# A change to a kernel

A Trainium2 kernel in Tile. Each change is traced through the code before it is run; then its result is given, and at the end why.

## The inputs

From the reference program:

~~~python
D_MODEL = 1024
BATCH = 1
SEQ = 1024
DEPTH = 2
GRID_W = 64
CTX_LEN = 256
HEAD_DIM = 64
ROPE_THETA = 10000.0
EPS = 1e-6
ATTN_SCALE = HEAD_DIM ** -0.5
Q_BLOCK = 128
ATT_WIDTH = D_MODEL // 2
ATT_HEADS = ATT_WIDTH // HEAD_DIM
ATT_KV_HEADS = ATT_HEADS // 4
ATT_GROUP = ATT_HEADS // ATT_KV_HEADS
ATT_KV_WIDTH = ATT_KV_HEADS * HEAD_DIM
POOL_WINDOWS = (2, 4, 8, 16)
POOL_WIDTH = D_MODEL // 4
POOL_GROUP_DIM = POOL_WIDTH // len(POOL_WINDOWS)
NA_WIDTH = D_MODEL // 4
NA_HEADS = NA_WIDTH // HEAD_DIM
NA_KH_MAX = 8
NA_KW = 16
MIX_WIDTH = ATT_WIDTH + POOL_WIDTH + NA_WIDTH
IN_SPLITS = (ATT_WIDTH, ATT_KV_WIDTH, ATT_KV_WIDTH, ATT_WIDTH,
             POOL_WIDTH, POOL_WIDTH,
             NA_WIDTH, NA_WIDTH, NA_WIDTH, NA_WIDTH)
IN_OFFSETS = tuple(int(o) for o in np.cumsum((0,) + IN_SPLITS))
IN_WIDTH = IN_OFFSETS[-1]
SPLIT_POINTS = IN_OFFSETS[1:-1]
kernel_name = "hybrid_parallel_heads_diffusion_block"
_drawn_inputs = setup_inputs
def setup_inputs(seed: int = 0) -> dict:
    key = jax.random.key(seed)
    ks = jax.random.split(key, 16)
    f32 = jnp.float32
    n = lambda k, shape: jax.random.normal(k, shape, f32)
    return {
        "x": n(ks[0], (BATCH, SEQ, D_MODEL)),
        "c": n(ks[1], (BATCH, D_MODEL)),
        "ctx": n(ks[2], (BATCH, CTX_LEN, D_MODEL)),
        "c_ctx": n(ks[3], (D_MODEL,)),
        "norm_gain": 1.0 + 0.02 * n(ks[4], (DEPTH, D_MODEL)),
        "w_mod": 0.5 * D_MODEL ** -0.5 * n(ks[5], (DEPTH, D_MODEL, 3 * D_MODEL)),
        "b_mod": 0.02 * n(ks[6], (DEPTH, 3 * D_MODEL)),
        "w_in": D_MODEL ** -0.5 * n(ks[7], (DEPTH, D_MODEL, IN_WIDTH)),
        "att_q_gain": 1.0 + 0.02 * n(ks[8], (DEPTH, HEAD_DIM)),
        "att_k_gain": 1.0 + 0.02 * n(ks[9], (DEPTH, HEAD_DIM)),
        "pool_w": POOL_GROUP_DIM ** -0.5 * n(ks[10], (DEPTH, len(POOL_WINDOWS), POOL_GROUP_DIM, POOL_GROUP_DIM)),
        "pool_scale": 1.0 + 0.02 * n(ks[11], (DEPTH, POOL_WIDTH)),
        "na_q_gain": 1.0 + 0.02 * n(ks[12], (DEPTH, HEAD_DIM)),
        "na_k_gain": 1.0 + 0.02 * n(ks[13], (DEPTH, HEAD_DIM)),
        "na_rpb": 0.1 * n(ks[14], (DEPTH, NA_HEADS, 2 * NA_KH_MAX - 1, 2 * NA_KW - 1)),
        "w_out": MIX_WIDTH ** -0.5 * n(ks[15], (DEPTH, MIX_WIDTH, D_MODEL)),
    }
def setup_inputs(seed=0):
    import zlib
    import numpy as np
    out = dict(_drawn_inputs(seed))
    spreads = {}
    factors = {'ctx': 5.203,
     'norm_gain': 8.0,
     'b_mod': 4.77,
     'att_q_gain': 8.0,
     'att_k_gain': 8.0,
     'pool_scale': 8.0,
     'na_q_gain': 8.0,
     'na_k_gain': 8.0,
     'na_rpb': 28.187}
    for name, (base, spread) in spreads.items():
        noise = np.random.default_rng([zlib.crc32(name.encode()), seed]).standard_normal(out[name].shape)
        drawn = base * np.exp(spread * noise) if base else spread * noise
        out[name] = __import__('jax').numpy.asarray(drawn.astype(out[name].dtype))
    for name, factor in factors.items():
        out[name] = (out[name] * factor).astype(out[name].dtype)
    return out
~~~

## The kernel

This version passes the check below. Parts that the changes do not touch are left out, as marked.

~~~python
from contextlib import ExitStack
import concourse.bass as bass
import concourse.tile as tile
from concourse import mybir
from concourse._compat import with_exitstack
F32 = mybir.dt.float32
F32R = mybir.dt.float32r
BF16 = mybir.dt.bfloat16
AF = mybir.ActivationFunctionType
ALU = mybir.AluOpType
AX = mybir.AxisListType
PSUM = bass.MemoryType.PSUM
DRAM = bass.MemoryType.DRAM
P = 128
D = 1024
SEQ = 1024
CTX = 256
NT = SEQ + CTX
DEPTH = 2
KT = D // P
NTL = SEQ // P
NTT = NT // P
HD = 64
EPS = 1e-6
FAR = 1e30
PB = 7
QB = 6
GA_AHEAD = 8
C_AQ, C_AK, C_AG, C_BZ, C_NQ, C_NV, C_NG = 0, 512, 768, 1280, 1792, 2304, 2560
POOL_W = (2, 4, 8, 16)
RPB_PAD = 64
RPB_H = 15 * 31
RPB_S = 2 * RPB_PAD + DEPTH * 4 * RPB_H
def na_keys(j):
    if j < 2:
        return 0, 4, 6 - 2 * j
    if j < 6:
        return j - 2, 5, None
    return 4, 4, 14 - 2 * j
class _Env:
    pass
class _Lag:
    def __init__(self):
        self.q = []
    def later(self, k, fn):
        self.q.append((k, fn))
    def tick(self):
        due = [fn for k, fn in self.q if k <= 0]
        self.q = [(k - 1, fn) for k, fn in self.q if k > 0]
        for fn in due:
            fn()
    def flush(self):
        while self.q:
            self.tick()
@with_exitstack
def hybrid_block_kernel(
    ctx: ExitStack,
    tc: tile.TileContext,
    x, c, ctx_in, c_ctx, norm_gain, w_mod, b_mod, w_in, att_q_gain, att_k_gain,
    pool_w, pool_scale, na_q_gain, na_k_gain, na_rpb, w_out,
    k_ident, k_cos, k_sin, k_mask, k_edge, k_sel,
    out,
):
    nc = tc.nc
    PE, ACT, DVE, POOL, SP = nc.tensor, nc.scalar, nc.vector, nc.gpsimd, nc.sync
    def pool(name, bufs=1, space=None, side=None):
        kw = {}
        if space is not None:
            kw["space"] = space
        if space is not DRAM:
            kw["reuse_waits"] = "tile"
        if side is not None:
            kw["side"] = side
        return tc.tile_pool(name=name, bufs=bufs, **kw)
# ... lines 75 to 80 left out
    ps_b = [pss.tile([P, 512], F32, name=f"ps_b{i}") for i in range(3)]
    ps_c = pss.tile([P, 512], F32, name="ps_c")
    wide = _Env()
    wide.n, wide.b = 0, 0
    wide.px = ctx.enter_context(ExitStack())
    def use_banks(kind):
        wide.px.close()
        wp_ = wide.px.enter_context(pool(f"psw{wide.b}_{wide.n}", 1, PSUM))
        n, w = (4, 512) if kind == "one" else (2, 1024)
        wide.t = [wp_.tile([P, w], F32, name=f"ps_w{i}") for i in range(n)]
    def ps_wide(name):
        wide.n += 1
        return wide.t[wide.n % len(wide.t)]
    ps_pair = ps_bank = ps_wide
    def ps_one(name):
        wide.b += 1
        return ps_b[wide.b % 3]
    def ps_acc(name):
        return ps_c
    def dt_(shape, name, dt=F32):
        return dram.tile(shape, dt, name=name)
    modd = [dt_([2, 3 * D], f"modd{l}") for l in range(DEPTH)]
    rpbd = dt_([64, RPB_S], "rpbd")
    xs = dt_([NTT, P, D], "xs")
    qad = dt_([4, 2, P, NT], "qad")
    kad = dt_([1, 2, P, NT], "kad")
    qnd = dt_([2, 2, P, NT], "qnd")
    knd = dt_([2, 2, P, NT], "knd")
    agd = dt_([4, P, SEQ], "agd")
    agc = dt_([2, P, 512], "agc")
    ngd = dt_([NTT, P, 256], "ngd")
    upd = dt_([2, P, NT], "upd")
    ident = const.tile([P, P], F32, name="ident")
    SP.dma_start(out=ident, in_=k_ident)
    ones = const.tile([P, 64], F32, name="ones")
    DVE.memset(ones, 1.0)
    onec = const.tile([P, 1], F32, name="onec")
    DVE.memset(onec, 1.0)
    cmask = const.tile([P, 64], F32, name="cmask")
    SP.dma_start(out=cmask, in_=k_mask)
    edge = const.tile([P, 2, 16], F32, name="edge")
    gcol = const.tile([P, 4, DEPTH], F32, name="gcol")
    def load_gains():
        for i, g in enumerate((na_k_gain, att_k_gain, att_q_gain, na_q_gain)):
            for hf in range(2):
                SP.dma_start(out=gcol[hf * 64:(hf + 1) * 64, i, :], in_=g.rearrange("l d -> d l"))
        for i, v in ((2, 0.125), (3, -0.125)):
            DVE.tensor_scalar(out=gcol[:, i], in0=gcol[:, i], scalar1=v, scalar2=None, op0=ALU.mult)
    hh = const.tile([P, KT, NT], F32R, name="hh")
    hl = const.tile([P, KT, NT], F32R, name="hl")
    cvec = const.tile([P, KT, 2], F32, name="cvec")
    acol = const.tile([P, DEPTH, 2, KT], F32, name="acol")
    bcol = const.tile([P, DEPTH, 2, KT], F32, name="bcol")
    nbcol = const.tile([P, DEPTH, 2, KT], F32, name="nbcol")
    def rsqrt(v, n, tag):
        t = small.tile([P, n], F32, tag=tag + "t", name="rs_t")
        y = small.tile([P, n], F32, tag=tag + "y", name="rs_y")
        a = small.tile([P, n], F32, tag=tag + "a", name="rs_a")
        ACT.activation(out=t, in_=v, func=AF.Ln)
        ACT.activation(out=y, in_=t, func=AF.Exp, scale=-0.5)
        DVE.tensor_tensor(out=a, in0=y, in1=y, op=ALU.mult)
        DVE.scalar_tensor_tensor(out=a, in0=a, scalar=-0.5, in1=v, op0=ALU.mult, op1=ALU.mult)
        DVE.scalar_tensor_tensor(out=y, in0=a, scalar=1.5, in1=y, op0=ALU.add, op1=ALU.mult)
        return y
    def sigmoid(dst, src):
        ACT.activation(out=dst, in_=src, func=AF.Exp, scale=-1.0)
        ACT.activation(out=dst, in_=dst, func=AF.Ln, bias=onec)
        ACT.activation(out=dst, in_=dst, func=AF.Exp, scale=-1.0)
    def mod_part(l, c0, wpool, wbufs):
        st = _Env()
        def step(k):
            if k == 0:
                st.b = wpool.tile([P, 256], F32, name="bmod")
                for n in range(4):
                    SP.dma_start(out=st.b[32 * n:32 * n + 2],
                                 in_=b_mod[l, c0 + n * 256:c0 + (n + 1) * 256].unsqueeze(0).to_broadcast([2, 256]))
                st.ps = ps_acc("ps_mod")
            t = wpool.tile([P, D], F32, name="wmod", bufs=wbufs)
            SP.dma_start(out=t, in_=w_mod[l, k * P:(k + 1) * P, c0:c0 + D])
# ... lines 160 to 162 left out
            if k == KT - 1:
                m = wpool.tile([P, 256], F32, name="msb")
                for n in range(4):
                    r = slice(32 * n, 32 * n + 2)
                    DVE.tensor_tensor(out=m[r], in0=st.ps[r, 0:256], in1=st.b[r], op=ALU.add)
                    SP.dma_start(out=modd[l][:, c0 + n * 256:c0 + (n + 1) * 256], in_=m[r])
        return [lambda k=k: step(k) for k in range(KT)]
    def mod_cols(l):
        g = small.tile([P, KT], F32, tag="gcol", name="gcol")
        SP.dma_start(out=g, in_=norm_gain[l].rearrange("(k p) -> p k", p=P))
        for v in range(2):
            SP.dma_start(out=bcol[:, l, v, :], in_=modd[l][v, 0:D].rearrange("(k p) -> p k", p=P))
            s = small.tile([P, KT], F32, tag="scol", name="scol")
            SP.dma_start(out=s, in_=modd[l][v, D:2 * D].rearrange("(k p) -> p k", p=P))
            DVE.scalar_tensor_tensor(out=acol[:, l, v, :], in0=s, scalar=1.0, in1=g, op0=ALU.add, op1=ALU.mult)
            DVE.tensor_scalar(out=nbcol[:, l, v, :], in0=bcol[:, l, v, :], scalar1=-1.0, scalar2=None, op0=ALU.mult)
    def rows3(t):
        return t.rearrange("p (k c) -> p k c", c=P)
    def h_norm(n, hp=None):
        ss = small.tile([P, 4], F32, tag="lnss", name="lnss")
        xts, outs = [], []
        def add(xt):
            o = rows3(hp.tile([P, D], F32, name="xn", bufs=4)) if hp else hl[:, :, NTL * P:(NTL + 1) * P]
            i = len(xts)
            xts.append(xt)
            outs.append(o if hp else xt)
            ACT.activation(out=o, in_=xt, func=AF.Square, accum_out=ss[:, i:i + 1])
        def done():
            vv = small.tile([P, 4], F32, tag="lnv", name="lnv")
            DVE.tensor_scalar(out=vv[:, :n], in0=ss[:, :n], scalar1=1.0 / D, scalar2=EPS, op0=ALU.mult, op1=ALU.add)
            y = rsqrt(vv[:, :n], n, "ln")
            for i, xt in enumerate(xts):
                DVE.tensor_scalar(out=outs[i], in0=xt, scalar1=y[:, i:i + 1], scalar2=None, op0=ALU.mult)
            return outs
        return add, done
    def h_norm_all(xts):
        add, done = h_norm(len(xts))
        for xt in xts:
            add(xt)
        return done()
    def h_steps(l, t0, xns, hp, tname="htmp"):
        n = len(xns)
        v = 0 if t0 < NTL else 1
        w = n * P
        def step(k):
            ps = ps_one("ps_ht")
            for i in range(n):
                PE.transpose(ps[:, i * P:(i + 1) * P], xns[i][:, k, :], ident)
            a, b, nb = acol[:, l, v, k:k + 1], bcol[:, l, v, k:k + 1], nbcol[:, l, v, k:k + 1]
            dst = hh[:, k, t0 * P:t0 * P + w]
            ACT.activation(out=dst, in_=ps[:, :w], func=AF.Identity, scale=a, bias=b)
            tmp = hp.tile([P, 512], F32, name=tname, bufs=2)
            POOL.tensor_scalar(out=tmp[:, :w], in0=dst.bitcast(F32), scalar1=1.0, scalar2=nb, op0=ALU.mult, op1=ALU.add)
            DVE.scalar_tensor_tensor(out=hl[:, k, t0 * P:t0 * P + w], in0=ps[:, :w], scalar=a, in1=tmp[:, :w],
                                     op0=ALU.mult, op1=ALU.subtract)
        return [lambda k=k: step(k) for k in range(KT)]
    def x_rows(t):
        return x[0, t * P:(t + 1) * P, :] if t < NTL else ctx_in[0, (t - NTL) * P:(t - NTL + 1) * P, :]
    def split_w(pair, raw, cols):
        ACT.activation(out=pair[0][:, cols], in_=raw, func=AF.Copy)
        DVE.tensor_tensor(out=pair[1][:, cols], in0=raw, in1=pair[0][:, cols].bitcast(F32), op=ALU.subtract)
    CHUNKS = ((0, 4), (4, 4), (8, 2))
    wst = ExitStack()
    wp = wst.enter_context(pool("wp0", side="right"))
    pmx = ExitStack()
    pm = pmx.enter_context(pool("pm", side="right"))
    stx = ExitStack()
    stg = stx.enter_context(pool("stg"))
    todo = []
    def load_x(t0, n, tiles):
        for i, xt in enumerate(tiles):
            SP.dma_start(out=xt, in_=rows3(x_rows(t0 + i)))
        return tiles
    x0 = load_x(0, 4, [rows3(pm.tile([P, D], F32, name="xt", bufs=8)) for _ in range(4)])
    vrow = pm.tile([40, P], F32, name="vrow")
    for r, v in ((0, c[0]), (8, c_ctx), (16, norm_gain[0]), (24, b_mod[0, 0:2 * D])):
        v = v.rearrange("(k p) -> k p", p=P)
        SP.dma_start(out=vrow[r:r + v.shape[0]], in_=v)
    sel = pm.tile([P, 2], F32, name="sel")
    SP.dma_start(out=sel, in_=k_sel)
    def mod_load(j):
        blk = stg.tile([P, KT, 256], F32, name="wmod", bufs=4)
        for i in range(2):
            SP.dma_start(out=blk[:, :, i * P:(i + 1) * P],
                         in_=w_mod[0, :, i * D + j * P:i * D + (j + 1) * P].rearrange("(k p) c -> p k c", p=P))
        return blk
    def mod_rows(blk):
        ps = ps_acc("ps_mod")
        for k in range(KT):
            g = k % 4 * 32
            PE.matmul(ps[g:g + 32, 0:256], csel[:, k, :], blk[:, k, :], start=(k < 4), stop=(k >= 4))
        m = pm.tile([P, 256], F32, name="mrows", bufs=2)
        ACT.activation(out=m, in_=ps[:, 0:256], func=AF.Copy)
        return m
    def mod_set(j, m):
        ps = ps_one("ps_sel")
        for i in range(2):
            PE.matmul(ps[:, 2 * i:2 * i + 2], m[:, i * P:(i + 1) * P], sel, start=True, stop=True)
        DVE.tensor_scalar(out=acol[:, 0, :, j], in0=ps[:, 2:4], scalar1=vcol[:, 32 + j:33 + j], scalar2=vcol[:, 16 + j:17 + j],
                          op0=ALU.add, op1=ALU.mult)
        DVE.tensor_scalar(out=bcol[:, 0, :, j], in0=ps[:, 0:2], scalar1=vcol[:, 24 + j:25 + j], scalar2=None, op0=ALU.add)
        DVE.tensor_scalar(out=nbcol[:, 0, :, j], in0=bcol[:, 0, :, j], scalar1=-1.0, scalar2=None, op0=ALU.mult)
    blocks = [mod_load(0)]
    ps = ps_one("ps_v")
    PE.transpose(ps[:, 0:40], vrow, ident[0:40, 0:40])
    vcol = pm.tile([P, 40], F32, name="vcol")
    DVE.tensor_copy(vcol, ps[:, 0:40])
    DVE.tensor_scalar(out=vcol[:, 32:40], in0=vcol[:, 32:40], scalar1=1.0, scalar2=None, op0=ALU.add)
    csig = pm.tile([P, 16], F32, name="csig")
    sigmoid(csig, vcol[:, 0:16])
    for v in range(2):
        DVE.tensor_tensor(out=cvec[:, :, v], in0=vcol[:, v * KT:(v + 1) * KT], in1=csig[:, v * KT:(v + 1) * KT], op=ALU.mult)
    csel = pm.tile([P, KT, 32], F32, name="csel")
    DVE.memset(csel, 0.0)
    DVE.tensor_copy(csel[:, :, 0:2], cvec)
    first_h = h_steps(0, 0, h_norm_all(x0), wp, "sig")
    def emit_bias(kz):
        z = kz.tile([64, RPB_PAD], F32, name="rpbz")
        DVE.memset(z, 0.0)
        SP.dma_start(out=rpbd[:, 0:RPB_PAD], in_=z)
        SP.dma_start(out=rpbd[:, RPB_S - RPB_PAD:], in_=z)
        SP.dma_start(out=rpbd[:, RPB_PAD:RPB_S - RPB_PAD],
                     in_=na_rpb.rearrange("l h a b -> (l h a b)").unsqueeze(0).to_broadcast([64, DEPTH * 4 * RPB_H]))
    def head(src, h, kind, cols):
        return src[h // 2, kind, h % 2 * 64:(h % 2 + 1) * 64, cols]
    def load_parts(t, src, h, cols, top=0):
        for kind in range(2):
            i = kind ^ top
            SP.dma_start(out=t[i * 64:(i + 1) * 64].bitcast(F32), in_=head(src, h, kind, cols))
    for l in range(DEPTH):
        last = l == DEPTH - 1
        ntq = NTL if last else NTT
        chunks = ((0, 512), (512, 512)) if last else ((0, 512), (512, 512), (1024, 256))
        lag = _Lag()
        env = _Env()
        left, right = ("right", "left") if l else ("left", "right")
        if l:
            wst = ExitStack()
            wp = wst.enter_context(pool(f"wp{l}", side=right))
        else:
            use_banks("one")
        def fill(n=1):
            for _ in range(n):
                if todo:
                    todo.pop(0)()
        def load_w_tile(cols, k):
            wh = wp.tile([P, 512], F32R, name="wh", bufs=9)
            wl = wp.tile([P, 512], F32R, name="wl", bufs=9)
            raw = wp.tile([P, 512], F32, name="wraw", bufs=4)
            o = 0
            for c0, w in cols:
                SP.dma_start(out=raw[:, o:o + w], in_=w_in[l, k * P:(k + 1) * P, c0:c0 + w])
                o += w
            split_w((wh, wl), raw[:, :o], slice(0, o))
            return wh, wl
        def load_w(cols):
            return [load_w_tile(cols, k) for k in range(KT)]
        def proj_tok(W, t, n, off=0):
            ps = ps_bank("ps_tok")
            ts_ = slice(t * P, (t + 1) * P)
            for k in range(KT):
                wh, wl = W[k]
                a, b = hh[:, k, ts_], hl[:, k, ts_]
                PE.matmul(ps[:, :n], a, wh[:, off:off + n], start=(k == 0), stop=False)
                PE.matmul(ps[:, :n], a, wl[:, off:off + n], start=False, stop=False)
                PE.matmul(ps[:, :n], b, wh[:, off:off + n], start=False, stop=(k == KT - 1))
            return ps
        def feat_step(ps, W, k, f, t0, n):
            wh, wl = W[k]
            fs, ts_ = slice(f * P, (f + 1) * P), slice(t0, t0 + n)
            PE.matmul(ps[:, :n], wh[:, fs], hh[:, k, ts_], start=(k == 0), stop=False)
            PE.matmul(ps[:, :n], wh[:, fs], hl[:, k, ts_], start=False, stop=False)
            PE.matmul(ps[:, :n], wl[:, fs], hh[:, k, ts_], start=False, stop=(k == KT - 1))
        def proj_feat(W, f, t0, n, bank=None):
            ps = (bank or ps_bank)("ps_feat")
            for k in range(KT):
                feat_step(ps, W, k, f, t0, n)
            return ps
        def silu_to(dst, ps, n, s=None):
            s = s or wp.tile([P, 512], F32, name="sig", bufs=2)
            sigmoid(s[:, :n], ps)
            DVE.tensor_tensor(out=dst, in0=ps, in1=s[:, :n], op=ALU.mult)
        ntok = SEQ if last else NT
        L = ntok + (24 if last else 32)
        streams = [(0, 8, SEQ)] + ([] if last else [(SEQ, 24 + SEQ, CTX)])
        def pool_mix(f):
            z = zt[:, f]
            sa = pb.tile([P, NT + 32], F32, name="sa", tag="sa")
            sb = pb.tile([P, NT + 32], F32, name="sb", tag="sb")
            pl = pb.tile([P, NT], F32, name="pl")
            cur, nxt, wid = z, sa, 1
            for g in range(2 * f + 2):
# ... lines 355 to 358 left out
                if g >= 2 * f:
                    r = slice((g - 2 * f) * 64, (g - 2 * f + 1) * 64)
                    for d0, o, nn in streams:
                        lo = o - wid // 2
# ... lines 363 to 367 left out
        def pool_out(f, pl):
            wbd = pb.tile([P, P], F32, name="wbd", bufs=2)
# ... lines 370 to 372 left out
            psc = pb.tile([P, 1], F32, name="psc", bufs=2)
            SP.dma_start(out=psc, in_=pool_scale[l, f * P:(f + 1) * P].unsqueeze(1))
            for t0, n in chunks:
                ps = ps_one("ps_pb")
                PE.matmul(ps[:, :n], wbd, pl[:, t0:t0 + n], start=True, stop=True)
                DVE.scalar_tensor_tensor(out=ub[:, f, t0:t0 + n], in0=ps[:, :n], scalar=psc, in1=ub[:, f, t0:t0 + n],
                                         op0=ALU.mult, op1=ALU.mult)
                SP.dma_start(out=upd[f, :, t0:t0 + n], in_=ub[:, f, t0:t0 + n])
        def pool_in(f, t0, n, ps):
            if f < 2:
                o = t0 + (8 if t0 < SEQ else 24)
                ACT.activation(out=zt[:, f, o:o + n], in_=ps[:, :n], func=AF.Copy)
            else:
                silu_to(ub[:, f - 2, t0:t0 + n], ps[:, :n], n)
        if l:
            W = early_w + [load_w_tile([(C_BZ, 512)], k) for k in range(2, KT)]
# ... lines 389 to 392 left out
            for i in range(2):
                for k in range(2):
                    for f in (2 * i, 2 * i + 1):
                        feat_step(banks[f], W, k, f, 0, 512)
            for k in range(2, KT):
                for f in range(4):
                    feat_step(banks[f], W, k, f, 0, 512)
                if k > 3:
                    fill(2)
            oprx.close()
            prex.close()
            W[:2] = [load_w_tile([(C_BZ, 512)], k) for k in range(2)]
        else:
            W = []
            banks = [ps_bank("ps_feat") for _ in range(4)]
            rows = None
            x1 = [rows3(pm.tile([P, D], F32, name="xt", bufs=8)) for _ in range(4)]
            for j in range(KT + 4):
                if j < KT:
                    W.append(load_w_tile([(C_BZ, 512)], j))
                    if j + 1 < KT:
                        blocks.append(mod_load(j + 1))
                    if 2 <= j < 6:
                        load_x(2 + j, 1, x1[j - 2:j - 1])
                    nxt = mod_rows(blocks[j])
                if 1 <= j <= KT:
                    mod_set(j - 1, rows)
                    first_h[j - 1]()
                if j == 4:
                    add1, done1 = h_norm(4)
                if 4 <= j < 8:
                    add1(x1[j - 4])
                if j == 7:
                    todo += h_steps(0, 4, done1(), wp, "sig")
                if j == KT:
                    SP.dma_start(out=edge, in_=k_edge)
                    x2 = load_x(NTL, 2, [rows3(pm.tile([P, D], F32, name="xt", bufs=8)) for _ in range(2)])
                if j == KT + 2:
                    todo += h_steps(0, NTL, h_norm_all(x2), wp, "sig")
                rows = nxt
                if j > KT:
                    fill(2)
                if 3 <= j < KT + 3:
                    for f in range(4):
                        feat_step(banks[f], W, j - 3, f, 0, 512)
            stx.close()
        lay = ExitStack()
        lp = lay.enter_context(pool(f"lay{l}", side=left))
        if l:
            av = lp.tile([P, NTT, 128], F32, name="av")
        nv = lp.tile([P, NTT, 256], F32, name="nv")
        if not l:
            av = lp.tile([P, NTT, 128], F32, name="av")
        pbx = ExitStack()
        pb = pbx.enter_context(pool(f"pb{l}", side=left))
        env.pb = pb
        zt = pb.tile([P, 2, NT + 32], F32, name="zt")
        ub = pb.tile([P, 2, NT], F32, name="ub")
        DVE.memset(zt[:, :, 0:8], 0.0)
        DVE.memset(zt[:, :, 8 + SEQ:24 + SEQ], 0.0)
        if not last:
            DVE.memset(zt[:, :, 24 + NT:32 + NT], 0.0)
        for f in range(2):
            pool_in(f, 0, 512, banks[f])
        fill(2)
        for f in range(2, 4):
            pool_in(f, 0, 512, banks[f])
        for t0, n in chunks[1:2]:
            for f in range(4):
                pool_in(f, t0, n, proj_feat(W, f, t0, n, ps_one if l or f == 3 else None))
                fill(3)
        for t0, n in chunks[2:]:
            banks = [ps_bank("ps_feat") for _ in range(4)]
            for k in range(KT):
                for f in range(4):
                    feat_step(banks[f], W, k, f, t0, n)
            for f in range(4):
                pool_in(f, t0, n, banks[f])
        if l:
            use_banks("one")
        if l == 0:
# ... lines 474 to 476 left out
            for c0 in (0, D, 2 * D):
                todo += mod_part(1, c0, modp, 2)
            todo.append(lambda: mod_cols(1))
        pb = pbx.enter_context(pool(f"pc{l}", side=left))
        if l == 0:
            emit_bias(pb)
        pl = pool_mix(0)
        W = load_w([(C_NG, 256)])
        if l == 0:
            load_gains()
        for t in range(ntq):
            ps = proj_tok(W, t, 256)
            g = wp.tile([P, 512], F32, name="gate", bufs=2)
            silu_to(g[:, :256], ps[:, :256], 256)
            SP.dma_start(out=ngd[t], in_=g[:, :256])
            fill()
            if t == 3:
                pool_out(0, pl)
# ... lines 495 to 497 left out
        W = load_w([(C_AK, 256), (C_NV, 256)])
        ipx = ExitStack()
        def open_ip():
            env.ip = ipx.enter_context(pool(f"ip{l}", side=left))
            ip = env.ip
            cs, sn = [ip.tile([P, NTL, 64], F32, name=n) for n in ("cos", "sin")]
# ... lines 504 to 506 left out
            for nm, gain in (("k", att_k_gain), ("q", att_q_gain)):
                g = ip.tile([P, 64], F32, name="g" + nm)
# ... lines 509 to 511 left out
                ct = ip.tile([P, NTL, 64], F32, name="ct" + nm)
                st = ip.tile([P, NTL, 64], F32, name="st" + nm)
# ... lines 514 to 523 left out
        def qk_norm(ps, nh, t, rope):
            ip = env.ip
            w = nh * 64
            sq = ip.tile([P, 512], F32, name="sq", bufs=2)
            ACT.activation(out=sq[:, :w], in_=ps, func=AF.Square)
            ss = small.tile([P, 8], F32, tag="qss", name="qss")
            DVE.reduce_sum(out=ss[:, :nh], in_=sq[:, :w].rearrange("p (h d) -> p h d", d=64), axis=AX.X)
            v = small.tile([P, 8], F32, tag="qv", name="qv")
            DVE.tensor_scalar(out=v[:, :nh], in0=ss[:, :nh], scalar1=1.0 / HD, scalar2=EPS, op0=ALU.mult, op1=ALU.add)
            y = rsqrt(v[:, :nh], nh, "qk")
            xn = ip.tile([P, 512], F32, name="qkn", bufs=3)
# ... lines 535 to 540 left out
            r = ip.tile([P, 512], F32, name="qkr", bufs=3)
            r2 = ip.tile([P, 512], F32, name="qkr2", bufs=1)
# ... lines 543 to 554 left out
        def qk_store(xr, np_, t, gain, dst):
            ps = ps_one("ps_qk").rearrange("p (a b) -> p a b", a=4)
            for i in range(np_):
                PE.transpose(ps[:, i, :], xr[:, i * P:(i + 1) * P], ident)
            hi = env.ip.tile([P, 4, P], F32R, name="qkhi", bufs=3)
            lo = env.ip.tile([P, 4, P], F32R, name="qklo", bufs=3)
            ts_ = slice(t * P, (t + 1) * P)
            if gain is None:
                ACT.activation(out=hi[:, :np_], in_=ps[:, :np_], func=AF.Copy)
# ... lines 564 to 571 left out
        for t in list(range(NTL, NTT)) + list(range(NTL)):
# ... lines 573 to 576 left out
            xr = qk_norm(ps[:, 0:128], 2, t, "k" if lat else None)
            fill()
            lag.later(2, lambda xr=xr, t=t, lat=lat: qk_store(xr, 1, t, None if lat else env.gc["ak"], kad))
            lag.tick()
        W = load_w([(C_AQ, 512)])
        for t in range(ntq):
            ps = proj_tok(W, t, 512)
            lat = t < NTL
            xr = qk_norm(ps, 8, t, "q" if lat else None)
            fill()
            lag.later(2, lambda xr=xr, t=t, lat=lat: qk_store(xr, 4, t, None if lat else env.gc["aq"], qad))
            lag.tick()
        W = load_w([(C_NQ, 512)])
        for t in range(NTT):
            if t < ntq:
                ps = proj_tok(W, t, 512)
                xr = qk_norm(ps, 8, t, None)
                lag.later(2, lambda xr=xr, t=t: qk_store(xr, 2, t, env.gc["nq"], qnd))
                lag.later(2, lambda xr=xr, t=t: qk_store(xr[:, 256:512], 2, t, env.gc["nk"], knd))
                fill()
            else:
                ps = proj_tok(W, t, 256, 256)
                xr = qk_norm(ps[:, 0:256], 4, t, None)
                lag.later(2, lambda xr=xr, t=t: qk_store(xr, 2, t, env.gc["nk"], knd))
            lag.tick()
        W = load_w([(C_AG, 512)])
        gates = []
        def gate_tok(t):
            ps = proj_tok(W, t, 512)
            g = wp.tile([P, 512], F32, name="gate", bufs=2)
            silu_to(g, ps, 512)
            SP.dma_start(out=agc[t - NTL], in_=g)
        def gate_out(ps, f, t0, n, s=None):
            g = s or wp.tile([P, 512], F32, name="gate", bufs=2)
            silu_to(g, ps, 512, s)
            SP.dma_start(out=agd[f, :, t0:t0 + n], in_=g)
        def gate_feat(f, t0, n):
            gate_out(proj_feat(W, f, t0, n, ps_one if f == 3 else None), f, t0, n)
        gates = [lambda t=t: gate_tok(t) for t in range(NTL, ntq)]
        gates += [lambda f=f, t0=t0, n=n: gate_feat(f, t0, n) for f in range(4) for t0, n in chunks[:2]]
        for g in gates[:2]:
            g()
            lag.tick()
        lag.flush()
        fill(len(todo))
        pmx.close()
        ipx.close()
        akx, attx = ExitStack(), ExitStack()
        ak_ = akx.enter_context(pool(f"attk{l}", side=left))
        tab_bufs = [(ak_.tile([P, 14, 64], F32, name=f"ntab{i}"), ak_.tile([P, 10, 64], F32, name=f"itab{i}")) for i in range(2)]
        def kst():
            return ak_.tile([P, NT], F32R, name="kst", bufs=6)
        def load_twice(t, src, h, kind):
            for i in range(2):
                SP.dma_start(out=t[i * 64:(i + 1) * 64].bitcast(F32), in_=head(src, h, kind, slice(0, NT)))
            return t
        def load_gk(g):
            k1, k2 = load_twice(kst(), kad, g, 1), kst()
            SP.dma_start(out=k2[64:128].bitcast(F32), in_=head(kad, g, 0, slice(0, NT)))
            POOL.memset(k2[0:64].bitcast(F32), 0.0)
            POOL.memset(k2[0:1].bitcast(F32), 1.0)
            return k1, k2
        def na_table(h):
            T, I = tab_bufs[h % 2]
            for qr in range(2):
                off = RPB_PAD + (l * 4 + h) * RPB_H + (1 - qr) * 31 + 15
                SP.dma_start(out=T[qr * 64:(qr + 1) * 64],
                             in_=bass.AP(rpbd.tensor, rpbd.offset + off, [[RPB_S - 1, 64], [31, 14], [1, 64]]))
            DVE.tensor_tensor(out=T, in0=cmask.unsqueeze(1).to_broadcast([P, 14, 64]), in1=T, op=ALU.subtract)
        def na_inner(h):
            T, I = tab_bufs[h % 2]
            ACT.activation(out=I, in_=T[:, 2:12], func=AF.Copy)
            POOL.memset(I[0:64, 8:10], FAR)
            POOL.memset(I[64:128, 0:1], FAR)
            POOL.memset(I[64:128, 9:10], FAR)
        def load_nq(h, c0, n):
            t = ak_.tile([P, 512], F32R, name="nq", tag="q", bufs=QB)
            load_parts(t[:, :n], qnd, h, slice(c0, c0 + n))
            return t
        cur = {}
        def na_keys_load(pr):
            places = [(hh[:, 2 + hi, :], hl[:, 2 + hi, :]) if pr else (kst(), kst()) for hi in range(2)]
            cur["k", pr] = places
            return [lambda hi=hi, i=i, r=r: SP.dma_start(out=places[hi][i][r * 64:(r + 1) * 64].bitcast(F32),
                                                        in_=head(knd, 2 * pr + hi, 1 - i, slice(0, NT)))
                    for hi in range(2) for i in range(2) for r in range(2)]
        def na_q(pr, cc):
            cur["q", pr, cc] = [load_nq(2 * pr + hi, cc * 512, 512 if cc < 2 else 256) for hi in range(2)]
# ... lines 665 to 667 left out
        for h in range(2):
            na_table(h)
        for g in gates[2:-1]:
            g()
        def store_u(f, t0, n, u, eng=DVE):
            dst = hh[:, f, t0:t0 + n]
            if eng is POOL:
                POOL.tensor_copy(out=dst, in_=u)
            else:
                ACT.activation(out=dst, in_=u, func=AF.Copy)
            eng.tensor_tensor(out=hl[:, f, t0:t0 + n], in0=u, in1=dst.bitcast(F32), op=ALU.subtract)
        def pool_u(f, t0, n):
            u = ap_.tile([P, 512], F32, name="fin", tag="fin", bufs=4)
            SP.dma_start(out=u[:, :n], in_=upd[f, :, t0:t0 + n])
            store_u(4 + f, t0, n, u[:, :n])
        def pair_unit(t, f, qs, ks, kbase, vs, k0, nk, tabs, gsrc, sign):
# ... lines 684 to 689 left out
            def load_gate():
                st.gate = ap_.tile([P, P], F32, name="ngate", bufs=3)
                SP.dma_start(out=st.gate, in_=gsrc)
            def scores(hi):
                if hi == 0 and env.att:
# ... lines 695 to 697 left out
                S = ps_pair("ps_s")
                segs = [(base, k0 * P, 512 - base), (512, k0 * P + 512 - base, 256)] if nk else []
                segs.append((768, SEQ, 256))
                for o, kc, n in segs:
                    kc -= kbase
                    PE.matmul(S[:, o:o + n], q1, k1[:, kc:kc + n], start=True, stop=False)
                    PE.matmul(S[:, o:o + n], q2, k2[:, kc:kc + n], start=False, stop=True)
                m = small.tile([P, 1], F32, tag="m2", name="m2")
                op = ALU.max if sign > 0 else ALU.min
                DVE.tensor_reduce(out=m, in_=S[:, 768:1024], axis=AX.X, op=op, negate=sign > 0)
                if nk:
                    m1 = small.tile([P, 1], F32, tag="m1", name="m1")
# ... lines 710 to 713 left out
            def weights(hi):
                if hi == 0:
                    if not env.att:
                        load_gate()
                    st.rg = ap_.tile([P, P], F32, name="rg", bufs=3)
                S, nm = st.s[hi]
                p = ap_.tile([P, 1024], F32, name="prob", tag="prob", bufs=PB)
                sm = small.tile([P, 1], F32, tag="sm", name="sm")
                ACT.activation(out=p[:, base:1024], in_=S[:, base:1024], func=AF.Exp, bias=nm, scale=float(sign), accum_out=sm)
                r = small.tile([P, 1], F32, tag="rr", name="rr")
                DVE.reciprocal(out=r, in_=sm)
                POOL.tensor_scalar(out=st.rg[:, hi * 64:(hi + 1) * 64], in0=st.gate[:, hi * 64:(hi + 1) * 64], scalar1=r,
                                   scalar2=0.0, op0=ALU.mult, op1=ALU.add)
                st.p[hi] = p
            def transposes(hi):
                p = st.p[hi]
                blocks = [p[:, base + i * P:base + (i + 1) * P] for i in range(nt)] + ([st.rg] if hi else [])
                pt = ap_.tile([P, 1024], F32, name="probt", tag="prob", bufs=PB)
                for i0 in range(0, len(blocks), 4):
                    part = blocks[i0:i0 + 4]
                    T = ps_one("ps_t")
                    for i, b in enumerate(part):
                        PE.transpose(T[:, i * P:(i + 1) * P], b, ident)
                    o = pt[:, i0 * P:(i0 + len(part)) * P]
                    if hi and i0:
                        DVE.tensor_copy(o, T[:, :len(part) * P])
                    else:
                        ACT.activation(out=o, in_=T[:, :len(part) * P], func=AF.Copy)
                st.pt[hi] = pt
            def values():
                o_ps = ps_acc("ps_o")
                for i, kt in enumerate(tiles):
                    for hi in range(2):
                        PE.matmul(o_ps[hi * 64:(hi + 1) * 64, 0:P], vs(hi, kt), st.pt[hi][:, i * P:(i + 1) * P],
                                  start=(i == 0), stop=(i == nt - 1))
                u = ap_.tile([P, P], F32, name="una", bufs=2)
                DVE.tensor_tensor(out=u, in0=o_ps[:, 0:P], in1=st.pt[1][:, nt * P:(nt + 1) * P], op=ALU.mult)
                store_u(f, t * P, P, u, POOL)
            return scores, weights, transposes, values
        units, before = [], {}
        for h in range(2):
            before[3 + h] = [lambda h=h: na_inner(h)]
        def early(i, fn):
            before.setdefault(max(i, 0), []).append(fn)
        order = [0, 1, 6, 7, 4, 5, 2, 3] + list(range(NTL, ntq))
        for pr in range(2):
            s0 = len(units)
            units += [("n", pr, t) for t in order]
            early(s0, lambda pr=pr: na_q(pr, 1))
            if not last:
                early(s0 + 4, lambda pr=pr: na_q(pr, 2))
            if pr == 0:
                for i, fn in enumerate(na_keys_load(1)):
                    early(s0 + 1 + i * (len(order) - 2) // 8, fn)
                for h in range(2):
                    early(s0 + 5 + h, lambda h=h: na_table(2 + h))
                early(len(units) - 1, lambda: na_q(1, 0))
                for h in range(2):
                    early(len(units) + 1 + h, lambda h=h: na_inner(2 + h))
            else:
                early(s0 + 4, lambda: gk(0))
        if not last:
            for g in range(2):
                for pr in range(2):
                    early(len(units) - 2, lambda f=2 * g + pr: ctx_q(f))
                    units += [("c", 2 * g + pr, t) for t in range(NTL, NTT)]
        early(len(units) - 4, lambda: gk(1))
        for i, (f, (t0, n)) in enumerate([(f, c) for f in range(2) for c in chunks]):
            early(2 + 2 * i, lambda f=f, t0=t0, n=n: pool_u(f, t0, n))
        def ctx_q(f):
            cur["cq", f] = []
            for hi in range(2):
                t2 = ap_.tile([P, 2, CTX], F32R, name="cq", tag="fin", bufs=4)
                load_parts(t2[:, 0], qad, 2 * f + hi, slice(SEQ, NT))
                POOL.memset(t2[0:64, 1].bitcast(F32), 0.0)
                SP.dma_start(out=t2[64:128, 1].bitcast(F32), in_=head(qad, 2 * f + hi, 1, slice(SEQ, NT)))
                cur["cq", f].append(t2)
        def make_unit(kind, pr, t):
            if kind == "n":
                cc = t // 4
                qt = cur["q", pr, cc]
                ts_ = slice((t - 4 * cc) * P, (t - 4 * cc + 1) * P)
                if t < NTL:
                    k0, nk, tr = na_keys(t)
                    tabs = [[b.rearrange("p a k -> p (a k)") for b in tb] for tb in tab_bufs]
                    tb = [tabs[hi][1] if tr is None else tabs[hi][0][:, tr * 64:tr * 64 + nk * P] for hi in range(2)]
                else:
                    k0, nk, tb = 0, 0, None
                return pair_unit(t, 6 + pr, lambda hi: (qt[hi][:, ts_], qt[hi][:, ts_]), cur["k", pr], 0,
                                 lambda hi, kt: nv[:, kt, (2 * pr + hi) * 64:(2 * pr + hi + 1) * 64], k0, nk, tb,
                                 ngd[t, :, pr * P:(pr + 1) * P], -1)
            f, g = pr, pr // 2
            cq = cur["cq", f]
            ts_ = slice((t - NTL) * P, (t - NTL + 1) * P)
            return pair_unit(t, f, lambda hi: (cq[hi][:, 0, ts_], cq[hi][:, 1, ts_]), [gk(g)] * 2, 0,
                             lambda hi, kt: av[:, kt, g * 64:(g + 1) * 64], 0, 0, None,
                             agc[t - NTL, :, f * P:(f + 1) * P], 1)
        gks = {}
        def gk(g):
            if g not in gks:
                gks[g] = load_gk(g)
            return gks[g]
        def ga_unit(cc, g, pr):
            f = 2 * g + pr
            cs = slice(cc * 512, (cc + 1) * 512)
            st = _Env()
            st.q1, st.q2 = (hh[:, f, cs], hl[:, f, cs]), [None] * 2
            st.p, st.acc = {}, [None] * 2
            def load():
                for hi in range(2):
                    load_parts(st.q1[hi], qad, 2 * f + hi, cs)
            def load2():
                for hi in range(2):
                    st.q2[hi] = ak_.tile([P, 512], F32R, name="gq", tag="q", bufs=QB)
                    load_parts(st.q2[hi], qad, 2 * f + hi, cs)
            def shift(i):
                hi, j = divmod(i, 10)
                if i == 0:
                    load2()
                    st.mx = small.tile([P, 2, 4, 3], F32, tag="gmx", name="gmx")
                q1, mx = st.q1[hi], st.mx[:, hi]
                k1 = gk(g)[0]
                S = ps_one("ps_m")
# ... lines 837 to 845 left out
                if hi and j == 9:
                    st.nn = small.tile([P, 8], F32, tag="gnn", name="gnn")
                    DVE.tensor_reduce(out=st.nn, in_=st.mx.rearrange("p h q k -> p (h q) k"), op=ALU.max, axis=AX.X, negate=True)
            def shift_rows():
                T = ps_one("ps_mt")
                PE.transpose(T[0:8, 0:P], st.nn, ident)
                r = ak_.tile([8, P], F32R, name="gmr", bufs=2)
                ACT.activation(out=r, in_=T[0:8, 0:P], func=AF.Copy)
                for hi in range(2):
                    SP.dma_start(out=st.q2[hi][0:1, :].rearrange("o (i p) -> o i p", p=P).bitcast(F32),
                                 in_=r[4 * hi:4 * hi + 4, :].bitcast(F32))
            def scores(hi, kp):
                k1, k2 = gk(g)
                S = ps_pair("ps_st").rearrange("p (a b) -> p a b", a=2)
                for i in range(2):
                    kc = slice((2 * kp + i) * P, (2 * kp + i + 1) * P)
                    PE.matmul(S[:, i, :], k1[:, kc], st.q1[hi], start=True, stop=False)
                    PE.matmul(S[:, i, :], k2[:, kc], st.q2[hi], start=False, stop=True)
                p = ap_.tile([P, 2, 512], F32, name="gp", tag="prob", bufs=PB)
# ... lines 865 to 867 left out
                if kp == 1:
                    st.acc[hi] = ap_.tile([P, 1024], F32, name="gacc", tag="prob", bufs=PB)
# ... lines 870 to 875 left out
            def values(kp, i):
                if kp == 0 and i == 0:
                    st.o = ps_acc("ps_go")
                kt = 2 * kp + i
                for hi in range(2):
                    PE.matmul(st.o[hi * 64:(hi + 1) * 64, :], av[:, kt, g * 64:(g + 1) * 64], st.p[hi, kp][:, i, :],
                              start=(kt == 0), stop=(kt == NTT - 1))
                if kt == NTT - 1:
                    st.osb = ap_.tile([P, 512], F32, name="gosb", tag="fin", bufs=4)
                    ACT.activation(out=st.osb, in_=st.o, func=AF.Copy)
            def finish():
# ... lines 887 to 889 left out
                gt = ap_.tile([P, 512], F32, name="ggate", tag="fin", bufs=4)
                SP.dma_start(out=gt, in_=agd[f, :, cs])
                r0 = ap_.tile([P, 512], F32, name="gr0", tag="fin", bufs=4)
                ACT.activation(out=r0, in_=s_ps, func=AF.Ln)
                ACT.activation(out=r0, in_=r0, func=AF.Exp, scale=-1.0)
                t1 = ap_.tile([P, 512], F32, name="gt1", tag="fin", bufs=4)
# ... lines 896 to 924 left out
        def shift_step(n, least=0):
            for _ in range(n):
                if len(shifts) > least:
                    shifts.pop(0)()
# ... lines 929 to 951 left out
        wo = [(pre.tile([P, D], F32R, name="woh0"), pre.tile([P, D], F32R, name="wol0"))]
        for i in range(2):
            raw = pre.tile([P, 512], F32, name="woraw")
# ... lines 955 to 984 left out
        def wo_tiles(k):
            return op.tile([P, D], F32R, name=f"woh{k}"), op.tile([P, D], F32R, name=f"wol{k}")
        if l:
            wo += [wo_tiles(k) for k in range(1, KT)]
            raws = [op.tile([P, D], F32, name=f"woraw{i}") for i in range(3)][::-1]
        else:
            raws = [op.tile([P, D], F32, name=f"woraw{i}") for i in range(2)]
            w7 = wo_tiles(KT - 1)
            wo += [wo_tiles(k) for k in range(1, KT - 1)] + [w7]
            raws.append(op.tile([P, D], F32, name="woraw2"))
        def load_wo(k):
            raw = raws[(k - 1) % 3]
            SP.dma_start(out=raw, in_=w_out[l, k * P:(k + 1) * P, :])
            split_w(wo[k], raw, slice(0, D))
# ... lines 999 to 1005 left out
        gb = opr.tile([P, D], F32, name="gateb")
        y = opr.tile([P, D], F32, name="yg")
# ... lines 1008 to 1010 left out
            def step(k):
                oh, ol = wo[k]
                a, b = hh[:, k, ts_], hl[:, k, ts_]
                for i2 in range(2):
                    cs = slice(i2 * 512, (i2 + 1) * 512)
                    PE.matmul(ps[:, i2, :], a, oh[:, cs], start=(k == 0), stop=False)
                    PE.matmul(ps[:, i2, :], a, ol[:, cs], start=False, stop=False)
                for i2 in range(2):
                    PE.matmul(ps[:, i2, :], b, oh[:, i2 * 512:(i2 + 1) * 512], start=False, stop=(k == KT - 1))
# ... lines 1020 to 1023 left out
        for t0, n in ochunks:
# ... lines 1025 to 1028 left out
            for i in range(n):
                t = t0 + i
                ts_ = slice(t * P, (t + 1) * P)
                xt = opr.tile([P, D], F32, name="xr", bufs=4)
# ... lines 1033 to 1053 left out
                else:
                    ps, f = proj_out(t)
                    for k in range(KT):
# ... lines 1057 to 1059 left out
                        if not last and t == NTL - 1 and k == 3:
                            early_w = []
                            for j in range(2):
                                w2 = pre.tile([P, D], F32R, name=("woh0", "wol0")[j])
                                w2 = w2[:, 0:512], w2[:, 512:1024]
                                raw = pre.tile([P, 512], F32, name="woraw")
# ... lines 1066 to 1081 left out
def _constants():
# ... lines 1083 to 1097 left out
    mask = np.tile(np.where(okc, 0.0, FAR).astype(np.float32), (2, 1))
# ... lines 1099 to 1107 left out
_INS = ['x', 'c', 'ctx', 'c_ctx', 'norm_gain', 'w_mod', 'b_mod', 'w_in', 'att_q_gain', 'att_k_gain',
        'pool_w', 'pool_scale', 'na_q_gain', 'na_k_gain', 'na_rpb', 'w_out']
_OUTS = [((1, 1024, 1024), 'float32')]
def kernel(**inputs):
# ... lines 1112 to 1118 left out
    for name in _INS:
        a = _np.ascontiguousarray(inputs[name])
        arrays[f"in_{name}_dram"] = a
        args.append(nc.dram_tensor(f"in_{name}_dram", a.shape, _mybir.dt.from_np(a.dtype), kind="ExternalInput").ap())
    for name, a in _constants().items():
        arrays[f"in_{name}_dram"] = a
        args.append(nc.dram_tensor(f"in_{name}_dram", a.shape, _mybir.dt.from_np(a.dtype), kind="ExternalInput").ap())
    for i, (shape, dtype) in enumerate(_OUTS):
        dt = _mybir.dt.from_np(_np.dtype(dtype))
        args.append(nc.dram_tensor(f"out_{i}_dram", shape, dt, kind="ExternalOutput").ap())
# ... lines 1129 to 1134 left out
~~~

## The check

Each version is built for the chip and then run in the instruction-level simulator with its race detector on. The run must end, and the outputs must be finite and agree with the reference within bounds. A version can fail by a data race, a semaphore race, a deadlock, NaN or inf, wrong values, a read of memory that it has not written, or a refusal by the build. The simulator fills memory that was never written with NaN and refuses most reads of bytes that still belong to an earlier tile. Tile gives a tile its slot at its first write; tiles of one tag take their slots in the order in which the code first writes them, while other ready work may be reordered; a deadlock over slots is found when the kernel is built.

## Change 1, to the kernel above

~~~diff
--- before.py
+++ after.py
@@ -92,9 +92,10 @@
         wide.n += 1
         return wide.t[wide.n % len(wide.t)]
     ps_pair = ps_bank = ps_wide
+    wide.ring = ps_b
     def ps_one(name):
         wide.b += 1
-        return ps_b[wide.b % 3]
+        return wide.ring[wide.b % len(wide.ring)]
     def ps_acc(name):
         return ps_c
     def dt_(shape, name, dt=F32):
@@ -233,7 +234,6 @@
         for i, xt in enumerate(tiles):
             SP.dma_start(out=xt, in_=rows3(x_rows(t0 + i)))
         return tiles
-    x0 = load_x(0, 4, [rows3(pm.tile([P, D], F32, name="xt", bufs=8)) for _ in range(4)])
     vrow = pm.tile([40, P], F32, name="vrow")
     for r, v in ((0, c[0]), (8, c_ctx), (16, norm_gain[0]), (24, b_mod[0, 0:2 * D])):
         v = v.rearrange("(k p) -> k p", p=P)
@@ -255,7 +255,7 @@
         ACT.activation(out=m, in_=ps[:, 0:256], func=AF.Copy)
         return m
     def mod_set(j, m):
-        ps = ps_one("ps_sel")
+        ps = ps_acc("ps_sel")[:, 256:260]
         for i in range(2):
             PE.matmul(ps[:, 2 * i:2 * i + 2], m[:, i * P:(i + 1) * P], sel, start=True, stop=True)
         DVE.tensor_scalar(out=acol[:, 0, :, j], in0=ps[:, 2:4], scalar1=vcol[:, 32 + j:33 + j], scalar2=vcol[:, 16 + j:17 + j],
@@ -263,6 +263,7 @@
         DVE.tensor_scalar(out=bcol[:, 0, :, j], in0=ps[:, 0:2], scalar1=vcol[:, 24 + j:25 + j], scalar2=None, op0=ALU.add)
         DVE.tensor_scalar(out=nbcol[:, 0, :, j], in0=bcol[:, 0, :, j], scalar1=-1.0, scalar2=None, op0=ALU.mult)
     blocks = [mod_load(0)]
+    x0 = load_x(0, 4, [rows3(pm.tile([P, D], F32, name="xt", bufs=8)) for _ in range(4)])
     ps = ps_one("ps_v")
     PE.transpose(ps[:, 0:40], vrow, ident[0:40, 0:40])
     vcol = pm.tile([P, 40], F32, name="vcol")
@@ -342,6 +343,10 @@
             s = s or wp.tile([P, 512], F32, name="sig", bufs=2)
             sigmoid(s[:, :n], ps)
             DVE.tensor_tensor(out=dst, in0=ps, in1=s[:, :n], op=ALU.mult)
+        def gate_out(ps, f, t0, n, s=None):
+            g = s or wp.tile([P, 512], F32, name="gate", bufs=2)
+            silu_to(g, ps, 512, s)
+            SP.dma_start(out=agd[f, :, t0:t0 + n], in_=g)
         ntok = SEQ if last else NT
         L = ntok + (24 if last else 32)
         streams = [(0, 8, SEQ)] + ([] if last else [(SEQ, 24 + SEQ, CTX)])
@@ -405,36 +410,46 @@
         else:
             W = []
             banks = [ps_bank("ps_feat") for _ in range(4)]
+            wide.ring = ps_b[:1]
+            G = []
             rows = None
             x1 = [rows3(pm.tile([P, D], F32, name="xt", bufs=8)) for _ in range(4)]
             for j in range(KT + 4):
                 if j < KT:
                     W.append(load_w_tile([(C_BZ, 512)], j))
+                    G.append((hh[:, j, 512:768], hh[:, j, 768:1024]))
+                    raw = wp.tile([P, 512], F32, name="wraw", bufs=4)
+                    SP.dma_start(out=raw[:, 0:256], in_=w_in[l, j * P:(j + 1) * P, C_AG:C_AG + 256])
+                    split_w(G[j], raw[:, 0:256], slice(0, 256))
                     if j + 1 < KT:
                         blocks.append(mod_load(j + 1))
-                    if 2 <= j < 6:
-                        load_x(2 + j, 1, x1[j - 2:j - 1])
+                    if 3 <= j < 7:
+                        load_x(1 + j, 1, x1[j - 3:j - 2])
                     nxt = mod_rows(blocks[j])
                 if 1 <= j <= KT:
                     mod_set(j - 1, rows)
                     first_h[j - 1]()
-                if j == 4:
+                if j == 5:
                     add1, done1 = h_norm(4)
-                if 4 <= j < 8:
-                    add1(x1[j - 4])
-                if j == 7:
+                if 5 <= j < 9:
+                    add1(x1[j - 5])
+                if j == KT:
                     todo += h_steps(0, 4, done1(), wp, "sig")
-                if j == KT:
+                    wide.ring = [ps_b[0], ps_c]
                     SP.dma_start(out=edge, in_=k_edge)
                     x2 = load_x(NTL, 2, [rows3(pm.tile([P, D], F32, name="xt", bufs=8)) for _ in range(2)])
                 if j == KT + 2:
                     todo += h_steps(0, NTL, h_norm_all(x2), wp, "sig")
                 rows = nxt
                 if j > KT:
-                    fill(2)
+                    fill()
                 if 3 <= j < KT + 3:
                     for f in range(4):
                         feat_step(banks[f], W, j - 3, f, 0, 512)
+                    if j > KT:
+                        fill()
+                    for f in range(2):
+                        feat_step(ps_b[1 + f], G, j - 3, f, 0, 512)
             stx.close()
         lay = ExitStack()
         lp = lay.enter_context(pool(f"lay{l}", side=left))
@@ -454,9 +469,14 @@
             DVE.memset(zt[:, :, 24 + NT:32 + NT], 0.0)
         for f in range(2):
             pool_in(f, 0, 512, banks[f])
-        fill(2)
+        fill()
         for f in range(2, 4):
             pool_in(f, 0, 512, banks[f])
+        if not l:
+            for f in range(2):
+                gate_out(ps_b[1 + f], f, 0, 512)
+            wide.ring = ps_b
+        fill()
         for t0, n in chunks[1:2]:
             for f in range(4):
                 pool_in(f, t0, n, proj_feat(W, f, t0, n, ps_one if l or f == 3 else None))
@@ -606,14 +626,11 @@
             g = wp.tile([P, 512], F32, name="gate", bufs=2)
             silu_to(g, ps, 512)
             SP.dma_start(out=agc[t - NTL], in_=g)
-        def gate_out(ps, f, t0, n, s=None):
-            g = s or wp.tile([P, 512], F32, name="gate", bufs=2)
-            silu_to(g, ps, 512, s)
-            SP.dma_start(out=agd[f, :, t0:t0 + n], in_=g)
         def gate_feat(f, t0, n):
             gate_out(proj_feat(W, f, t0, n, ps_one if f == 3 else None), f, t0, n)
         gates = [lambda t=t: gate_tok(t) for t in range(NTL, ntq)]
-        gates += [lambda f=f, t0=t0, n=n: gate_feat(f, t0, n) for f in range(4) for t0, n in chunks[:2]]
+        gates += [lambda f=f, t0=t0, n=n: gate_feat(f, t0, n) for f in range(4) for t0, n in chunks[:2]
+                  if l or f > 1 or t0]
         for g in gates[:2]:
             g()
             lag.tick()
~~~

### Trace

1. The diff, hunk by hunk.
 - `ps_one` now takes from `wide.ring`, first `ps_b` (three banks).
 - `x0` loads move below `mod_load(0)`; tag "xt", 8 slots.
 - `mod_set` leaves a `ps_one` bank for `ps_c[:, 256:260]`.
 - `gate_out` moves up, text unchanged.
 - Layer 0 start: ring cut to `ps_b[:1]`. A list `G` puts split weights for `C_AG..C_AG+256` in `hh[:, j, 512:1024]`, with an extra "wraw" tile per trip. The x1 loads and `add1` move one trip later, and `todo +=` moves from j=7 to j=8. Ring becomes `[ps_b[0], ps_c]` at j=8. `fill(2)` becomes two `fill()` in different places, and `feat_step` into `ps_b[1]`, `ps_b[2]` is added.
 - After the loop: `fill(2)` split into two `fill()`, two `gate_out` calls, ring restored.
 - `gates` drops f=0,1 at t0=0 in layer 0.

2. Moved `x0`. `h_norm_all(x0)` in `first_h = ...` still follows the loads, and `xt` slots 0-3 are still first written before x1's. Only DMA issue order changes. Closed.

3. `mod_set` in the bank of `mod_rows`. Can its `start=True` spoil the open sums? A `first_mm` clears the bits of the whole 2 KiB bank in each written quadrant, as the Trainium skill's PSUM page states. In trip j, `mod_rows(blocks[j])` issues k=0..3 with start and k=4..7 with accumulation, then ACT copies `ps[:, 0:256]`. `mod_set(j-1, rows)` comes after that in the code. The bank is one tile, so the ACT read and the PE writes are ordered, and PE writes to the bank keep queue order. The sums are complete and copied before the clear. Each pair of columns in `mod_set` is a single start/stop matmul, and the next `mod_rows` starts afresh in each quadrant. Closed by `ACT.activation(out=m, in_=ps[:, 0:256], ...)`.

4. Ring. Can `ps_one` hand out a bank holding the gate sums? `ps_v` took `ps_b[1]` before the loop and is copied out by `DVE.tensor_copy(vcol, ...)`. The sums open in `ps_b[1]`, `ps_b[2]` at j=3 with `start=(k == 0)` and stop at j=10. During j=1..8 `first_h` sees only `ps_b[0]`. From j=8 the ring adds `ps_c`; the last `mod_set` (index 7) runs earlier in that trip, and `mod_rows` stops at j=7. `wide.ring = ps_b` comes after both `gate_out` calls. Closed.

5. `G` operands. `hh` is F32R, like "wh". `split_w` writes `G[j][0]` by ACT and `G[j][1]` by DVE, 256 columns each; `feat_step` slices f=0 as 0:128 and f=1 as 128:256. The moving side is `hh[:, k, 0:512]` and the `hl` counterpart, written by `first_h[k]` in trip k+1 and read in trip k+3. Closed.

6. x1 timing. Loads at j=3..6 fill x1[0..3] with token tiles 4..7 (`1 + j`). `add1` at j=5..8 reads x1[0..3]; `done1()` at j=8 follows the last `add1`. x2 reuses slots of `x0` after `first_h[7]` in the same trip. Closed.

7. Does a `todo` step overwrite `G[k]` before its read? `step(k)` of `h_steps(0, 4, ...)` writes `hh[:, k, 512:1024]` and `hl[:, k, 512:1024]`. G[0] is read at j=3, G[6] at j=9, G[7] at j=10. Step 0 is popped at j=9 at the earliest and step 6 or 7 only after the loop. The write-after-read holds.

8. How many steps are popped before their output is read? The list is empty until j=8, where eight steps enter. KT=8, so j runs 0..11.
 - Old code: `fill(2)` at j=9, 10, 11 gives 6, then `fill(2)` after `pool_in` gives 8. That is exactly k=0..7.
 - New code, j=9: `fill()` pops step 0; inside `if 3 <= j < KT + 3`, `fill()` pops step 1.
 - j=10: steps 2 and 3; x2's eight steps are appended behind.
 - j=11: the first `fill()` pops step 4. The second stands inside `if 3 <= j < KT + 3`, that is j < 11, so it is not reached.
 - After `pool_in` for f=0,1: step 5. After the `gate_out` block: step 6.
 The total is seven, and step 7 is still in `todo`.

9. Who reads step 7's bytes next? `for t0, n in chunks[1:2]` has t0=512, n=512. Its first trip calls `proj_feat(W, 0, 512, 512, ...)`, which runs `feat_step` for k=0..7 and reads `hh[:, 7, 512:1024]` and `hl[:, 7, 512:1024]`. The `fill(3)` which would pop step 7 follows `pool_in` of this f=0 trip. Could dependency order rescue it? No: the read is traced before the write, so step 7 becomes a later write that waits for the read.

10. What lies there? `hh[:, 7, 512:1024]` holds G[7], the gate weights: finite but wrong. For `hl[:, 7, 512:1024]`, the earlier writers are `first_h` (columns 0:512) and the Square scratch of `h_norm` (1024:1152). `G` lives in `hh` only. Layer 0 has no earlier writer of those `hl` columns, so the second matmul of `feat_step` at k=7 reads bytes never written, NaN in the simulator. The result enters `zt[:, 0, 520:1032]` through `pool_in`.

11. Remaining places. `gate_out` writes `agd[f, :, 0:512]` for f=0,1, exactly the two gates dropped by `if l or f > 1 or t0`; `gates[:2]` in layer 0 are still the two `gate_tok` calls. Tags "gate" and "sig" exist already in `wp`. Layer 1 never enters the changed branch, and its ring is `ps_b`. The unprinted parts of `pool_mix` and `ga_unit` do not bear on step 9.

12. Weighing. One fault is found, and it is certain on every schedule: one `fill()` too few, so the f=0 projection of tokens 512..1023 reads `hl[:, 7, 512:1024]` before its first write. The stale weights in `hh` would give wrong values by themselves, but the unwritten read is met in the same k=7 group and shows as NaN. The forecast is a failure by a read of memory never written.

Verdict before the run: it reads memory that it has not written, or goes out of bounds (chance of passing: 3 in 100).

### Result

The version read memory that it had not written, or went out of bounds.

~~~text
RuntimeError: Attempt to read data for sbuf tensor hl_96 (id: 13) accessed memory that's uninitialized
~~~

## Trying a fix

Steps 8 to 10 found this fault. The message's `hl_96` is the tile `hl`, whose columns 512:1024 at k=7 are read before their first write. The trip j=11 has to pop two steps, as it did before the change.

~~~diff
--- before.py
+++ after.py
@@ -443,5 +443,5 @@
                 rows = nxt
                 if j > KT:
-                    fill()
+                    fill(2 if j == KT + 3 else 1)
                 if 3 <= j < KT + 3:
                     for f in range(4):
~~~

Trips 9, 10 and 11 now pop two steps each, and the two later `fill()` calls pop steps 6 and 7, so all eight precede the projection of tokens 512 to 1023. G[7] is read at j=10, before step 7 overwrites it. Both steps at j=11 take banks from `[ps_b[0], ps_c]`, clear of the open sums. The remaining risk is a fault in the reuse of `ps_c` that the unwritten read hid. Chance of passing: 88 in 100.

The patched version passed the check.

The pass confirms that the pops were one short; it does not show the order on a chip, where the patched version was not run. The patch cures the fault and keeps every part of the change. The cause's "has to pop two steps" is too strong: the last `fill()` before `chunks[1:2]`, made `fill(2)`, would trace the eighth step before the projection as well.

## Why change 1 failed

Tile takes its dependencies from program order, so a deferred step supplies a reader only if it is popped before that reader is traced. Before the change, three `fill(2)` calls in the loop and one after it popped all eight steps.

By the code a chip would be harmed too (not run): the projection would use stale `hl` bytes and the gate weights left in `hh`.

The trace in hindsight. The forecast was right. Steps 8 to 10 decided it, and the pass of the patched version bears them out.

The result also bears out the statement of step 10 that those `hl` columns had no earlier writer. The message shows a refused read, where step 12 said that the read "shows as NaN"; on that point it was wrong. No deciding step rested on left-out lines.

To carry over. When a change splits or moves the calls that drain a list of deferred steps, count the pops on every trip, the last trips outside a guard included, and compare the total with the steps that the next reader needs.
